# A change to a kernel

A Trainium2 kernel in Tile. Each change is traced through the code before it is run; then its result is given, and at the end why.

## The inputs

From the reference program:

~~~python
D_MODEL = 1024
BATCH = 1
SEQ = 512
DEPTH = 1
GRID_W = 64
CTX_LEN = 256
EPS = 1e-6
N_MOD = 6
SSD_HEADS = 16
SSD_HEAD_DIM = 64
SSD_INNER = SSD_HEADS * SSD_HEAD_DIM
SSD_GROUPS = 2
SSD_REP = SSD_HEADS // SSD_GROUPS
SSD_STATE = 128
SSD_CONV = 5
SSD_CHUNK = 128
SSD_XBC = SSD_INNER + 2 * SSD_GROUPS * SSD_STATE
CONV_DIM = 768
CONV_WIDTH = 31
POOL_DIM = 768
POOL_WINDOWS = (2, 4, 8, 16)
POOL_GROUPS = len(POOL_WINDOWS)
POOL_GROUP_DIM = POOL_DIM // POOL_GROUPS
POOL_OUT_DIM = D_MODEL // POOL_GROUPS
N_BRANCH = 3
FFN_HIDDEN = -(-(8 * D_MODEL) // (3 * 256)) * 256
IN_WIDTHS = (SSD_INNER, SSD_XBC, 2 * SSD_HEADS, 2 * CONV_DIM, POOL_DIM, N_BRANCH * D_MODEL)
IN_DIM = sum(IN_WIDTHS)
SPLIT_POINTS = tuple(int(v) for v in np.cumsum(IN_WIDTHS)[:-1])
kernel_name = 'hybrid_ssd_conformer_pool_dit_block'
_first_inputs = setup_inputs
~~~

The reference program's inputs, by name, type and shape:

~~~text
x: float32 [1, 512, 1024]
c: float32 [1, 1024]
ctx: float32 [1, 256, 1024]
c_ctx: float32 [1024]
w_ada: float32 [1, 1024, 6144]
b_ada: float32 [1, 6144]
norm1_g: float32 [1, 1024]
norm2_g: float32 [1, 1024]
w_in: float32 [1, 1024, 7968]
ssd_conv_w: float32 [1, 5, 1536]
ssd_conv_b: float32 [1, 1536]
ssd_a_log: float32 [1, 2, 16]
ssd_dt_bias: float32 [1, 2, 16]
ssd_d: float32 [1, 16]
ssd_norm_g: float32 [1, 1024]
ssd_w_out: float32 [1, 1024, 1024]
cv_dw_w: float32 [1, 31, 768]
cv_dw_b: float32 [1, 768]
cv_ln_g: float32 [1, 768]
cv_ln_b: float32 [1, 768]
cv_w_out: float32 [1, 768, 1024]
pool_w: float32 [1, 4, 192, 256]
pool_scale: float32 [1, 1024]
w_out: float32 [1, 1024, 1024]
ffn_w_gate: float32 [1, 1024, 2816]
ffn_w_up: float32 [1, 1024, 2816]
ffn_w_down: float32 [1, 2816, 1024]
final_g: float32 [1024]
~~~

## The kernel

This version passes the check below. Parts that the changes do not touch are left out, as marked.

~~~python
from collections import deque
from contextlib import ExitStack, contextmanager
import concourse.bass as bass
import concourse.tile as tile
from concourse import mybir
from concourse._compat import with_exitstack
F32 = mybir.dt.float32
F32R = mybir.dt.float32r
AF = mybir.ActivationFunctionType
ALU = mybir.AluOpType
P = 128
T = 512
TC = 256
KT = 8
EPS = 1e-6
NFF = 22
PLAIN_HEAD = 3
PLAIN_TAIL = 1
NW = 8
NM = 3
GATES_BEFORE_LN = 5
WOUT_HALVED = 3
CONV_STEPS_EARLY = (30, 18)
CONV_STEPS_XBC = (0, 0, 0, 1, 1, 1, 2, 2, 2, 2, 2, 2)
TAILS_KEPT_XBC = (1, 1, 1, 1, 1, 0, 0, 0, 0, 0, 0, 0)
I_CV, I_PL, I_XBC, I_Z, I_G1, I_G0 = 0, 12, 26, 38, 46, 54
VEC_FIELDS = [
    ("b_ada", 48),
    ("norm1_g", 8),
    ("norm2_g", 8),
    ("final_g", 8),
    ("conv_b", 12),
    ("conv_w", 60),
    ("dw_b", 6),
    ("dw_w", 186),
    ("ln_g", 6),
    ("ln_b", 6),
    ("pool_s", 8),
    ("ssd_g", 8),
]
VEC_OFF = {}
_o = 0
for _n, _w in VEC_FIELDS:
    VEC_OFF[_n] = _o
    _o += _w
NVEC = _o
@with_exitstack
def hybrid_block(ctx, tc, x, cx, cck, cc, wad, wada, vec, prm, cst, inv, win, wdt, wcv, wpl, wso, wout, wgu, wdn, out):
    nc = tc.nc
    class Ordered:
        def __init__(self, engine):
            self.engine = engine
        def __getattr__(self, name):
            op = getattr(self.engine, name)
            return lambda *a, **k: tc.keep_in_program_order(op(*a, **k))
    V, S, PE = (Ordered(e) for e in (nc.vector, nc.scalar, nc.tensor))
    per = ctx.enter_context(tc.tile_pool(name="per", bufs=1))
    psum = ctx.enter_context(tc.tile_pool(name="psum", bufs=1, space=bass.MemoryType.PSUM))
    dram = ctx.enter_context(tc.tile_pool(name="dram", bufs=1, space=bass.MemoryType.DRAM))
    uid = [0]
    def nm(s):
        uid[0] += 1
        return f"{s}_{uid[0]}"
    def pt(pool, shape, tag, bufs, dt=F32):
        return pool.tile(shape, dt, tag=tag, name=nm(tag), bufs=bufs)
    def mmp():
        return pt(psum, [P, T], "mm", 3)
    def psp():
        return pt(psum, [P, T], "ps", 4)
    def tmp():
        return pt(per, [P, T], "tmp", 4)
    vec_t = per.tile([P, NVEC], F32, tag="vec", name="vec_t")
    def vc(field, i, n=1):
        o = VEC_OFF[field] + i
        return vec_t[:, o : o + n]
    ident = per.tile([P, P], F32, tag="ident", name="ident")
    inv_t = per.tile([P, 6, 8], F32, tag="inv", name="inv_t")
    prm_t = per.tile([P, 80], F32, tag="prm", name="prm_t")
    junk = per.tile([P, 1], F32, tag="junk", name="junk")
    mean = per.tile([P, P], F32, tag="mean", name="mean")
    V.memset(mean, 1.0 / 1024)
    eps_t = per.tile([P, 1], F32, tag="eps", name="eps_t")
    V.memset(eps_t, EPS)
    mod_l = per.tile([P, 48], F32, tag="modl", name="mod_l")
    mod_c = per.tile([P, 16], F32, tag="modc", name="mod_c")
    m1_l = per.tile([P, 8], F32, tag="m1l", name="m1_l")
    m1_c = per.tile([P, 8], F32, tag="m1c", name="m1_c")
    m2_l = per.tile([P, 8], F32, tag="m2l", name="m2_l")
    neg = per.tile([P, 22], F32, tag="neg", name="neg")
    lng_n, ssg_n, fin_n = neg[:, 0:6], neg[:, 6:14], neg[:, 14:22]
    def load_raw(src, n):
        raw = pt(per, [P, 1024], "wr", 4)
        nc.sync.dma_start(raw[:, :n], src)
        return raw
    def load_unit(src, n=1024, urgent=True):
        raw = load_raw(src, n)
        hi = pt(per, [P, 1024], "whi", 3, F32R)
        lo = pt(per, [P, 1024], "wlo", 3, F32R)
        with tc.high_priority():
            S.copy(hi[:, :n], raw[:, :n])
            if urgent:
                V.tensor_tensor(lo[:, :n], raw[:, :n], hi[:, :n], ALU.subtract)
        if not urgent:
            V.tensor_tensor(lo[:, :n], raw[:, :n], hi[:, :n], ALU.subtract)
        return hi, lo
    def split(dst_hi, dst_lo, src):
        S.copy(dst_hi, src)
        V.tensor_tensor(dst_lo, src, dst_hi, ALU.subtract)
    def mm3(o, w, col, rhs, first, last):
        hi, lo = w
        rh, rl = rhs
        PE.matmul(o, hi[:, col : col + P], rh, start=first, stop=False)
        PE.matmul(o, hi[:, col : col + P], rl, start=False, stop=False)
        PE.matmul(o, lo[:, col : col + P], rh, start=False, stop=last)
    def rnorm(ms, n, r, k=1.0, alloc=tmp):
        y0 = alloc()[:, :n]
        S.activation(y0, ms, AF.Abs_reciprocal_sqrt, bias=eps_t, scale=k)
        a = alloc()[:, :n]
        V.tensor_tensor(a, y0, y0, ALU.mult)
        V.scalar_tensor_tensor(a, ms, EPS / k, a, ALU.add, ALU.mult)
        V.scalar_tensor_tensor(r, a, 3.0 / k, y0, ALU.subtract, ALU.mult)
    def sq_acc(acc, src, first, n, q=None):
        if first:
            S.activation(acc[:, :n], src, AF.Square)
        else:
            q = (tmp() if q is None else q)[:, :n]
            S.activation(q, src, AF.Square)
            V.tensor_tensor(acc[:, :n], acc[:, :n], q, ALU.add)
    ph1 = ExitStack()
    f1 = ph1.enter_context(tc.tile_pool(name="f1", bufs=1))
    def slot_a(dt=F32):
        return pt(f1, [P, 2, T], "A", 3, dt)
    def slot_w(dt=F32, shape=None):
        return pt(f1, shape or [P, T], "W", NW, dt)
    def slot_m(dt=F32, shape=None):
        return pt(f1, shape or [P, T], "M", NM, dt)
    def slot_h(shape, dt=F32):
        return pt(f1, shape, "H", 2, dt)
    def slot_c(dt=F32):
        return pt(f1, [P, 1024], "C5", 4, dt)
    def slot_x(shape):
        return pt(per, shape, "X", 1)
    hh = []
    for t in range(KT):
        hh.append((pt(per, [P, T], "hh", 8, F32R), pt(per, [P, T], "hl", 8, F32R)))
    cck_t = per.tile([P, 48], F32, tag="cck", name="cck_t")
    cct = per.tile([P, KT, 32], F32, tag="cct", name="cct")
    nc.sync.dma_start(cck_t, cck)
    V.memset(cct, 0.0)
    S.activation(cct[:, :, 0:2], cck_t[:, 0:16].rearrange("p (k c) -> p k c", c=2), AF.Silu)
    sel = cck_t[:, 16:48]
    def norm_sum(tiles, n):
        acc = pt(per, [P, T], "sum", 1)
        for t, xt in enumerate(tiles):
            sq_acc(acc, xt, t == 0, n)
        ms = psp()[:, :n]
        PE.matmul(ms, mean, acc[:, :n], start=True, stop=True)
        r = acc[:, :n]
        rnorm(ms, n, r)
        return r
    def make_h(xt, r, m1, s1, hi, lo):
        V.scalar_tensor_tensor(xt, xt, m1, r, ALU.mult, ALU.mult)
        S.activation(xt, xt, AF.Identity, bias=s1)
        split(hi, lo, xt)
    xraw = slot_x([P, 2, KT, 256])
    raws = {}
    def ada_load(i):
        raws[i] = xraw[:, i // 2 % 2] if i % 2 == 0 else slot_h([P, KT, 256])
        nc.sync.dma_start(raws[i], wad[i])
    def first_load(u):
        pre.append((load_raw(win[u], 1024), mmp()))
    keep_warm = pt(psum, [P, 4, P], "y", 1)
    def warm(n):
        for i in range(n):
            PE.matmul(keep_warm[:, i % 4, :], mean, mean, start=True, stop=True)
    def ada_mm(i):
        raw = raws[i]
        o = psp()[:, 0:256]
        for k in range(KT):
            g = slice(32 * (k % 4), 32 * (k % 4) + 32)
            PE.matmul(o[g, :], cct[:, k, :], raw[:, k, :], start=k < 4, stop=k >= 4)
        sb = slot_m()[:, 0:256]
        S.copy(sb, o)
        return sb
    def ada_out(i, sb):
        tp = psp()
        for q in range(2):
            PE.matmul(tp[:, 2 * q : 2 * q + 2], sb[:, q * P : (q + 1) * P], sel[:, 0:2], start=True, stop=True)
        t3 = tp[:, 0:4].rearrange("p (q c) -> p q c", c=2)
        bi = 8 * (1 - i % 2) + i // 2 * 2
        V.tensor_tensor(mod_l[:, bi : bi + 2], t3[:, :, 0], vc("b_ada", bi, 2), ALU.add)
        nc.vector.tensor_tensor(mod_c[:, bi : bi + 2], t3[:, :, 1], vc("b_ada", bi, 2), ALU.add)
        if i % 2 == 0:
            hs = slice(i, i + 2)
            V.scalar_tensor_tensor(m1_l[:, hs], mod_l[:, bi : bi + 2], 1.0, vc("norm1_g", i, 2), ALU.add, ALU.mult)
            V.tensor_scalar(m1_l[:, hs], m1_l[:, hs], -0.5, None, ALU.mult)
    def first(us, ks):
        for u in us:
            for k in ks:
                mm3(pre[u][1], pre[u][0], k * P, hh[k], k == 0, k == KT - 1)
    def first_split(u):
        hi, lo = pt(per, [P, 1024], "whi", 3, F32R), pt(per, [P, 1024], "wlo", 3, F32R)
        split(hi, lo, pre[u][0])
        pre[u] = (hi, lo), pre[u][1]
    def h_scale(*ts):
        for t in ts:
            V.scalar_tensor_tensor(xs[t], xs[t], m1_l[:, t : t + 1], r, ALU.mult, ALU.mult)
    def h_shift(*ts):
        for t in ts:
            s1 = mod_l[:, t : t + 1]
            S.activation(hh[t][0], xs[t], AF.Identity, bias=s1)
        for t in ts:
            s1 = mod_l[:, t : t + 1]
            V.scalar_tensor_tensor(hh[t][1], xs[t], s1, hh[t][0], ALU.add, ALU.subtract)
    def h_full(*ts):
        for t in ts:
            S.activation(xs[t], xs[t], AF.Identity, bias=mod_l[:, t : t + 1])
    def dt_mm(ks, o, h):
        for k in ks:
            g = slice(32 * (k % 4), 32 * (k % 4) + 32)
            hk = h[k] if isinstance(h, list) else h[:, k, :]
            PE.matmul(o[g, :], wdt_t[:, 32 * k : 32 * k + 32], hk, start=k < 4, stop=k >= 4)
    nc.sync.dma_start(vec_t, vec)
    xs, pre = [], []
    ada_load(0)
    for t in range(KT):
        xs.append(slot_w())
        nc.sync.dma_start(xs[t], x[:, t, :])
    ada_load(1)
    first_load(0)
# ... lines 231 to 259 left out
    wdt_t = slot_c()[:, 0:256]
    nc.sync.dma_start(wdt_t, wdt)
    first((0,), (0, 1))
    h_scale(2, 3)
# ... lines 264 to 287 left out
    V, S, PE = nc.vector, nc.scalar, nc.tensor
    pre = [o for _, o in pre]
    V.scalar_tensor_tensor(m1_c, mod_c[:, 8:16], 1.0, vc("norm1_g", 0, 8), ALU.add, ALU.mult)
    V.tensor_scalar(m1_c, m1_c, -0.5, None, ALU.mult)
    nc.sync.dma_start(ident, cst[:, 0, :])
    V.tensor_scalar(lng_n, vc("ln_g", 0, 6), -2.0 / 3, None, ALU.mult)
    V.tensor_scalar(ssg_n, vc("ssd_g", 0, 8), -1.0, None, ALU.mult)
    V.tensor_scalar(fin_n, vc("final_g", 0, 8), -0.5, None, ALU.mult)
    nc.sync.dma_start(inv_t, inv)
    nc.sync.dma_start(prm_t, prm)
    def drain(gen):
        for _ in gen:
            pass
    @contextmanager
    def later(n):
        keep = tc.cur_priority
        tc.cur_priority = keep + n
        yield
        tc.cur_priority = keep
    def win_tile(i, bank=mmp):
        if pre:
            return pre.pop(0)
        w = load_unit(win[i])
        o = bank()
        for k in range(KT):
            mm3(o, w, k * P, hh[k], k == 0, k == KT - 1)
        return o
    mrg = dram.tile([P, KT, 2, T], F32, name="mrg")
    gat = dram.tile([P, KT, 2, T], F32, name="gat")
    zd = dram.tile([P, KT, T], F32, name="zd")
    yd = dram.tile([P, KT, T], F32, name="yd")
    ud = dram.tile([P, 6, T], F32, name="ud")
    cumd = dram.tile([2, 4, 16, P], F32, name="cumd")
    def spill_tile(i, dst, silu):
        o = win_tile(i)
        sp = tmp()
        if silu:
            S.activation(sp, o, AF.Silu)
        else:
            S.copy(sp, o)
        nc.sync.dma_start(dst, sp)
    acc_cv = [slot_a() for _ in range(3)]
    def acv(j):
        return acc_cv[j // 2][:, j % 2, :]
    def conv31(j):
        ins, accs = [], []
        for e in range(2):
            i = 2 * j + e
            u = slot_u()
            nc.sync.dma_start(u, ud[:, i, :])
            S.activation(acv(i), u, AF.Identity, bias=vc("dw_b", i), scale=vc("dw_w", i * 31 + 15))
            ins.append(u.rearrange("p (r w) -> p r w", w=64))
            accs.append(acv(i).rearrange("p (r w) -> p r w", w=64))
        for d in (s * n for n in range(1, 16) for s in (1, -1)):
            o, q = slice(max(0, -d), 64 - max(0, d)), slice(max(0, d), 64 - max(0, -d))
# ... lines 343 to 346 left out
            yield
    convs = deque()
    def conv_steps(n, ins=None):
        with ExitStack() as st:
            st.enter_context(later(100000))
            if ins is not None:
                st.enter_context(tc.issue_after(ins.ins))
            while n and convs:
                if next(convs[0], 0) == 0:
                    convs.popleft()
                else:
                    n -= 1
    def slot_u():
        return pt(f1, [P, T], "U", 2)
# ... lines 361 to 376 left out
    def glu_pair(j):
        for i in (2 * j, 2 * j + 1):
            ob = win_tile(I_CV + 2 * i)
            sg = tmp()
            S.activation(sg, ob, AF.Sigmoid)
            oa = win_tile(I_CV + 2 * i + 1)
            V.tensor_tensor(sg, oa, sg, ALU.mult)
            nc.sync.dma_start(ud[:, i, :], sg)
        convs.append(conv31(j))
    xc = slot_x([P, 4, 1024])
    def pool_tile(i, o, res):
        pad = xc[:, 2 + i % 2, :].rearrange("p (r w) -> p r w", w=64)
        nc.gpsimd.memset(pad[:, 0:4, :], 0.0)
        nc.gpsimd.memset(pad[:, 12:16, :], 0.0)
        u = o.rearrange("p (r w) -> p r w", w=64)
        S.copy(pad[:, 4:12, :], u)
# ... lines 393 to 397 left out
        def shift_add(r0, r1, d):
            V.tensor_tensor(pad[:, r0:r1, :], pad[:, r0:r1, :], pad[:, r0 + d : r1 + d, :], ALU.add)
        def put(sl, src):
            n = sl.stop - sl.start
            V.tensor_tensor(d3[sl], src, inv_t[sl, i, :].unsqueeze(2).to_broadcast([n, 8, 64]), ALU.mult)
# ... lines 403 to 432 left out
        split(hi, lo, dst)
        res.append((hi, lo))
    hc = []
    def ctx_norm():
        x3 = xc[:, 0:2, :].rearrange("p a (t n) -> p (a t) n", n=TC)
        nc.sync.dma_start(x3, cx)
        xs_c = [x3[:, t, :] for t in range(KT)]
        r = norm_sum(xs_c, TC)
        hq = [slot_h([P, 4, 2, TC], F32R) for _ in range(2)]
        for t in range(KT):
            h = hq[t // 4][:, t % 4]
            make_h(xs_c[t], r, m1_c[:, t : t + 1], mod_c[:, t : t + 1], h[:, 0, :], h[:, 1, :])
            hc.append((h[:, 0, :], h.rearrange("p a n -> p (a n)")))
    def pool_all():
        plp, waiting = [], []
        def run_pooled():
            f, m, sg = waiting.pop(0)
            f(m, sg)
        for half in range(2):
            for i in range(3 * half, 3 * half + 3):
                pool_tile(i, win_tile(I_PL + 7 * half + i - 3 * half), plp)
                if waiting:
                    run_pooled()
            praw = load_raw(wpl[half], 1024)
            pw = []
            for e in range(2):
                hi, lo = slot_w(F32R), slot_w(F32R)
                split(hi, lo, praw[:, e * T : (e + 1) * T])
                pw.append((hi, lo))
            def pooled(m, sg, pw=pw):
                oy = psp()
                for q, kt in enumerate(((0, 1), (1, 2), (3, 4), (4, 5))[m // 2]):
                    col = q * 256 + (m % 2) * P
                    mm3(oy, pw[(m // 2) % 2], col, plp[kt], q == 0, q == 1)
                gp = tmp()
                V.scalar_tensor_tensor(gp, oy, vc("pool_s", m), sg, ALU.mult, ALU.mult)
                nc.sync.dma_start(mrg[:, m, 0, :], gp)
            for m in range(4 * half, 4 * half + 4):
                o = win_tile(I_PL + 7 * half + 3 + m - 4 * half)
                sg = tmp()
                S.activation(sg, o, AF.Sigmoid)
                waiting.append((pooled, m, sg))
                if len(waiting) > 1:
                    run_pooled()
        run_pooled()
# ... lines 478 to 489 left out
    dts = f1.tile([P, 6, 32], F32, tag="dts", name="dts")
    dte = f1.tile([P, 14, 32], F32, tag="dte", name="dte")
    wdec = f1.tile([P, 6, 32], F32, tag="wdec", name="wdec")
    tri = slot_w(shape=[P, 4, P])
    nc.sync.dma_start(tri, cst[:, 1:5, :])
    u_inc, l_inc, s_gt, s_lt = (tri[:, i, :] for i in range(4))
    misc = slot_w()
# ... lines 497 to 501 left out
    sbias = f1.tile([P, 4, 32], F32, tag="sbias", name="sbias")
    msk = f1.tile([P, P], mybir.dt.int32, tag="msk", name="msk")
    V.tensor_copy(msk, s_gt)
    def dt_all():
# ... lines 506 to 525 left out
        V.reciprocal(q, q)
        V.tensor_tensor(e, e, q, ALU.mult)
        t2 = slot_w()[:, :n]
        V.tensor_tensor(t2, e, e, ALU.mult)
        V.tensor_scalar(q, t2, 1.0 / 19, None, ALU.mult)
        for c in (17, 15, 13, 11, 9, 7, 5, 3):
            V.scalar_tensor_tensor(q, q, 1.0 / c, t2, ALU.add, ALU.mult)
        V.scalar_tensor_tensor(q, q, 1.0, e, ALU.add, ALU.mult)
        V.tensor_scalar(v, v, 0.0, None, ALU.max)
        V.scalar_tensor_tensor(dts.rearrange("p z c -> p (z c)"), q, 2.0, v, ALU.mult, ALU.add)
        d4 = dts.rearrange("p z (d h) -> p d z h", d=2)
        ea4 = ea.rearrange("p (d h) -> p d h", d=2)
        for d in range(2):
            V.scalar_tensor_tensor(
                dta[:, d], d4[:, d], -1.0, ea4[:, d].unsqueeze(1).to_broadcast([P, 6, 16]), ALU.mult, ALU.mult
            )
            V.tensor_scalar(lnd[:, d], d4[:, d, 0:4], 1e-37, None, ALU.max)
        lflat = misc[:, 192:320]
        S.activation(lflat, lflat, AF.Ln)
        pc = psp()
        p3 = pc[:, :448].rearrange("p (z c) -> p z c", c=32)
        for d, (inc, st) in enumerate(((u_inc, s_gt), (l_inc, s_lt))):
            hs = slice(16 * d, 16 * d + 16)
            PE.matmul(p3[:, 0:4, hs], inc, dta[:, d, 0:4], start=True, stop=True)
            PE.matmul(p3[:, 4:10, hs], st, dta[:, d], start=True, stop=False)
            PE.matmul(p3[:, 8 + d, hs], ones, dta[:, d, 5 - d], start=False, stop=True)
        PE.matmul(
            p3[:, 10:14, :].rearrange("p z (d h) -> p z d h", d=2),
            ones,
            dta[:, :, 0:4].rearrange("p d z h -> p z d h"),
            start=True,
            stop=True,
        )
        S.activation(dte.rearrange("p z c -> p (z c)"), pc[:, :448], AF.Exp)
        V.tensor_tensor(wdec, dts, dte[:, 4:10, :], ALU.mult)
        for d, inc in enumerate((u_inc, l_inc)):
            hs = slice(16 * d, 16 * d + 16)
            V.tensor_tensor(sbias[:, :, hs], lnd[:, d], p3[:, 0:4, hs], ALU.subtract)
            pl = psp()[0:16, :]
            for z in range(4):
                PE.matmul(pl[:, z * P : (z + 1) * P], dta[:, d, z, :], inc, start=z == 0, stop=z == 3)
            row = slot_w()[0:16, :]
            S.copy(row, pl)
            nc.sync.dma_start(cumd[d].rearrange("z h l -> h z l"), row.rearrange("h (z l) -> h z l", l=P))
    dt_all()
    glu_pair(2)
    pool_all()
    bt = f1.tile([P, 2, T], F32, tag="bt", name="bt")
    ct = f1.tile([P, 2, T], F32, tag="ct", name="ct")
    btok = f1.tile([P, 4, 2, P], F32, tag="btok", name="btok")
    btokc = slot_w(shape=[P, 2, 2, P])
    xtok = slot_x([P, 4, 1024])
    pinit = f1.tile([P, 2, 1024], F32, tag="pinit", name="pinit")
    mark = [V.tensor_copy(junk, eps_t)]
    def conv5(i, pad, n):
        a = slot_c()
        S.activation(a[:, 0:n], pad[:, 0:n], AF.Identity, bias=vc("conv_b", i), scale=vc("conv_w", i * 5))
        for k in range(1, 5):
            tap = V.scalar_tensor_tensor(
                a[:, 0:n], pad[:, k : n + k], vc("conv_w", i * 5 + k), a[:, 0:n], ALU.mult, ALU.add
            )
            mark.append(tap)
        return a
    def xbc_tail(i, pad):
        if i >= 10:
            a = conv5(i, pad, T)
            S.activation(ct[:, i - 10, :], a[:, 0:T], AF.Silu)
        elif i >= 8:
            g = i - 8
            a = conv5(i, pad, 772)
            S.activation(bt[:, g, :], a[:, 0:T], AF.Silu)
            S.activation(a[:, 516:772], a[:, 516:772], AF.Silu)
            yield
            tp = psp()
            for z in range(4):
                PE.transpose(tp[:, z * P : (z + 1) * P], bt[:, g, z * P : (z + 1) * P], ident)
            S.copy(btok[:, :, g, :], tp.rearrange("p (z n) -> p z n", n=P))
            tp = psp()
            for z in range(2):
                PE.transpose(tp[:, z * P : (z + 1) * P], a[:, 516 + z * P : 516 + (z + 1) * P], ident)
            S.copy(btokc[:, :, g, :], tp[:, :TC].rearrange("p (z n) -> p z n", n=P))
        else:
            a = conv5(i, pad, 772)
            S.activation(a[:, 0:772], a[:, 0:772], AF.Silu)
            yield
            tp = psp()
            for z in range(4):
                PE.transpose(tp[:, z * P : (z + 1) * P], a[:, z * P : (z + 1) * P], ident)
            S.copy(xtok[:, :, i * P : (i + 1) * P], tp.rearrange("p (z n) -> p z n", n=P))
            tpc = psp()
            for z in range(2):
                PE.transpose(tpc[:, z * P : (z + 1) * P], a[:, 516 + z * P : 516 + (z + 1) * P], ident)
            xw = slot_w(shape=[P, 2, 2, P])
            for d in range(2):
                V.tensor_tensor(
                    xw[:, d, :, :].rearrange("p z (h c) -> p z h c", c=64),
                    tpc[:, :TC].rearrange("p (z h c) -> p z h c", h=2, c=64),
                    wdec[:, 4:6, 16 * d + 2 * i : 16 * d + 2 * i + 2].unsqueeze(3).to_broadcast([P, 2, 2, 64]),
                    ALU.mult,
                )
            st = psp()
            for d in range(2):
                for z in range(2):
                    PE.matmul(
                        st[:, d * P : (d + 1) * P], btokc[:, z, i // 4, :], xw[:, d, z, :], start=z == 0, stop=z == 1
                    )
            S.copy(pinit[:, :, i * P : (i + 1) * P], st[:, :TC].rearrange("p (d n) -> p d n", n=P))
    silb = [None]
    def load_sil(t):
        nc.sync.dma_start(t, cc[0:1, :].to_broadcast([P, 1024]))
        tc.keep_in_program_order(S.activation(t, t, AF.Silu))
        silb[0] = t
    adas = deque()
    for i in range(24):
        adas.append(((2, 4, 3)[i // 8], i % 8))
    loaded = deque()
    def ada_rest(n=99):
        while loaded and n:
            i, raw = loaded.popleft()
            V.tensor_tensor_reduce(raw, raw, silb[0], 1.0, vc("b_ada", i), ALU.mult, ALU.add, mod_l[:, i : i + 1])
            n -= 1
    def ada(n=1):
        for _ in range(n):
            if adas:
                chunk, t = adas.popleft()
                loaded.append((chunk * 8 + t, load_raw(wada[(chunk - 2) * 8 + t], 1024)))
            if len(loaded) > 1 or not adas:
                ada_rest(1)
    load_sil(f1.tile([P, 1024], F32, tag="sil1", name="sil1"))
    tails = []
    for q, i in enumerate((8, 9, 10, 11, 0, 1, 2, 3, 4, 5, 6, 7)):
        w = load_unit(win[I_XBC + q])
        o = mmp()
        for k in range(KT):
            mm3(o, w, k * P, hh[k], k == 0, k == KT - 1)
        pad = slot_c()
        nc.gpsimd.memset(pad[:, 0:2], 0.0)
        nc.gpsimd.memset(pad[:, 514:518], 0.0)
        S.copy(pad[:, 2:514], o)
        if i < 10:
            oc = mmp()
            for k in range(KT):
                ks = slice(k * P, k * P + P)
                PE.matmul(oc, w[0][:, ks], hc[k][1], start=k == 0, stop=False, skip_group_check=True)
                PE.matmul(oc[:, :TC], w[1][:, ks], hc[k][0], start=False, stop=k == KT - 1, skip_group_check=True)
            nc.gpsimd.memset(pad[:, 774:776], 0.0)
            S.copy(pad[:, 518:774], oc[:, :TC])
            V.tensor_tensor(pad[:, 518:774], oc[:, TC:], pad[:, 518:774], ALU.add)
        conv_steps(CONV_STEPS_XBC[q], mark[-1])
        ada(q > 1)
        while len(tails) > TAILS_KEPT_XBC[q]:
            drain(tails.pop(0))
        tails.append(xbc_tail(i, pad))
        next(tails[-1], None)
    for g in tails:
        drain(g)
    msq = f1.tile([P, 2, T], F32, tag="msq", name="msq")
    def ssd_gen(g):
        gs = slice(g * 512, (g + 1) * 512)
        prun = slot_h([P, 4, 512])
        def h3(ap):
            return ap.rearrange("p (h c) -> p h c", c=64)
        def bc(ap):
            return ap.unsqueeze(2).to_broadcast([P, 8, 64])
        def heads(d):
            return slice(16 * d + 8 * g, 16 * d + 8 * g + 8)
        def step(d, z, src, dst):
            xw = slot_w()
            V.tensor_tensor(h3(xw), h3(xtok[:, z, gs]), bc(wdec[:, z, heads(d)]), ALU.mult)
            sp = psp()
            PE.matmul(sp, btok[:, z, g, :], xw, start=True, stop=True)
            V.tensor_tensor(h3(dst), h3(src), bc(dte[:, 10 + z, heads(d)]), ALU.mult)
            V.tensor_tensor(dst, dst, sp, ALU.add)
        pb = {3: pinit[:, 1, gs]}
        for z in (3, 2, 1):
            pb[z - 1] = prun[:, z - 1, :]
            step(1, z, pb[z], pb[z - 1])
        yield
        pf = pinit[:, 0, gs]
        for z in range(4):
            zs = slice(z * P, (z + 1) * P)
            zc = slot_w(shape=[P, 4, P])
            nc.sync.dma_start(zc, zd[:, 4 * g : 4 * g + 4, zs])
            dec = []
            for d in range(2):
                dec.append(pt(f1, [P, 8, P], "E", 4))
                nc.sync.dma_start(
                    dec[d].rearrange("p h l -> p (h l)"),
                    cumd[d : d + 1, z, 8 * g : 8 * g + 8, :].rearrange("d h l -> d (h l)").to_broadcast([P, 1024]),
                )
            cb = psp()
            PE.matmul(cb[:, :P], bt[:, g, zs], ct[:, g, zs], start=True, stop=True)
            cbs = pt(f1, [P, P], "cbs", 1)
            S.copy(cbs, cb[:, :P])
            cbd = pt(f1, [P, 16], "cbd", 2)
            junk = pt(f1, [P, P], "cbj", 1)
            V.tensor_tensor_reduce(junk, cbs, ident, 1.0, 0.0, ALU.mult, ALU.add, cbd[:, 8:9])
            V.scalar_tensor_tensor(
                cbd[:, 0:8], dts[:, z, heads(1)], cbd[:, 8:9], prm_t[:, 64 + 8 * g : 72 + 8 * g], ALU.mult, ALU.add
            )
            xd = slot_w()
            nc.gpsimd.tensor_tensor(h3(xd), h3(xtok[:, z, gs]), bc(cbd[:, 0:8]), ALU.mult)
            v = slot_w()
            yo = psp()
            PE.matmul(yo, ct[:, g, zs], pf, start=True, stop=True)
            V.tensor_tensor(h3(v), h3(yo), bc(dte[:, z, heads(0)]), ALU.mult)
            v2 = slot_w()
            yo = psp()
            PE.matmul(yo, ct[:, g, zs], pb[z], start=True, stop=True)
            V.tensor_tensor(h3(v2), h3(yo), bc(dte[:, z, heads(1)]), ALU.mult)
            V.tensor_tensor(v, v, xd, ALU.add)
            V.tensor_tensor(v, v, v2, ALU.add)
            if z < 3:
                dst = prun[:, 3, :] if z % 2 == 0 else pinit[:, 0, gs]
                step(0, z, pf, dst)
                pf = dst
            y = pt(psum, [P, 4, P], "y", 1)
            for q in range(4):
                PE.matmul(
                    y[:, q, :], v[:, q * P : (q + 1) * P], ident, start=q == 0, stop=False, is_transpose=True
                )
            for d in range(2):
                for j in range(8):
                    c = 16 * d + 8 * g + j
                    S.activation(dec[d][:, j, :], dec[d][:, j, :], AF.Identity, bias=sbias[:, z, c : c + 1])
            wt = dec[0]
            V.copy_predicated(wt, msk.unsqueeze(1).to_broadcast([P, 8, P]), dec[1])
            wf = wt.rearrange("p h l -> p (h l)")
            S.activation(wf, wf, AF.Exp)
            V.tensor_tensor(wt, wt, cbs.unsqueeze(1).to_broadcast([P, 8, P]), ALU.mult)
            for j in range(8):
                PE.matmul(
                    y[64 * (j % 2) : 64 * (j % 2) + 64, j // 2, :],
                    xtok[:, z, g * 512 + j * 64 : g * 512 + j * 64 + 64],
                    wt[:, j, :],
                    start=False,
                    stop=j > 5,
                )
            V.tensor_tensor(zc, y, zc, ALU.mult)
            sq = slot_w(shape=[P, 4, P])
            S.activation(sq, zc, AF.Square)
            V.tensor_tensor(sq[:, 0:2, :], sq[:, 0:2, :], sq[:, 2:4, :], ALU.add)
            V.tensor_tensor(sq[:, 0, :], sq[:, 0, :], sq[:, 1, :], ALU.add)
            ms = psp()
            PE.matmul(ms[:, :P], mean, sq[:, 0, :], start=True, stop=True)
            S.copy(msq[:, g, zs], ms[:, :P])
            nc.sync.dma_start(yd[:, 4 * g : 4 * g + 4, zs], zc)
            yield
    gens = [ssd_gen(0), ssd_gen(1)]
    for g in gens:
        next(g)
    with later(3000):
        for m in range(8):
            spill_tile(I_Z + m, zd[:, m, :], True)
    def gate_tiles(ms):
        for m in ms:
            spill_tile(I_G1 + m, gat[:, m, 1, :], False)
            spill_tile(I_G0 + m, gat[:, m, 0, :], False)
            ada(m % 4 == 3)
    with later(6000):
        gate_tiles(range(GATES_BEFORE_LN))
    conv_steps(1000, mark[-1])
    with later(4000):
        cv_norm()
    with later(7000):
        gate_tiles(range(GATES_BEFORE_LN, 8))
    with later(100000):
        cvy = []
        for j in range(6):
            f = slot_u()
            S.activation(f, acv(j), AF.Silu, bias=vc("ln_b", j), scale=lng_n[:, j : j + 1])
            p = slot_c(F32R) if j < 3 else slot_a(F32R).rearrange("p a b -> p (a b)")
            hi, lo = p[:, 0:T], p[:, T : 2 * T]
            split(hi, lo, f)
            cvy.append((hi, lo))
    with later(9000):
        for m in range(8):
            w = load_unit(wcv[m], 768)
            oc = mmp()
            for k in range(6):
                mm3(oc, w, k * P, cvy[k], k == 0, k == 5)
            sp = tmp()
            S.copy(sp, oc)
            nc.sync.dma_start(mrg[:, m, 1, :], sp)
            ada(m % 2)
    for z in range(4):
        for g in gens:
            next(g)
    tc.cur_priority += 20000
    y_hl = []
    for t in range(KT):
        f = slot_w()
        nc.sync.dma_start(f, yd[:, t, :])
        if t % 4 == 0:
            rnorm(msq[:, t // 4, :], T, msq[:, t // 4, :], 2.0, slot_u)
        V.scalar_tensor_tensor(f, f, ssg_n[:, t : t + 1], msq[:, t // 4, :], ALU.mult, ALU.mult)
        hi, lo = pt(per, [P, T], "hh", 8, F32R), pt(per, [P, T], "hl", 8, F32R)
        split(hi, lo, f)
        y_hl.append((hi, lo))
    mg = []
    for m in range(2):
        a = slot_h([P, 4, T], F32R)
        mg += [(a[:, 0, :], a[:, 1, :]), (a[:, 2, :], a[:, 3, :])]
    for m in range(4):
        mg.append((slot_w(F32R), slot_w(F32R)))
    for m in range(8):
        w = load_unit(wso[m])
        o = mmp()
        for k in range(KT):
            mm3(o, w, k * P, y_hl[k], k == 0, k == KT - 1)
        ga, mo = slot_a(), slot_c().rearrange("p (a b) -> p a b", b=T)
        nc.sync.dma_start(ga, gat[:, m])
        nc.sync.dma_start(mo, mrg[:, m])
        S.activation(ga, ga, AF.Sigmoid)
        V.tensor_tensor(mo[:, 1, :], mo[:, 1, :], ga[:, 1, :], ALU.mult)
        V.tensor_tensor(mo[:, 0, :], mo[:, 0, :], mo[:, 1, :], ALU.add)
        V.tensor_tensor(ga[:, 0, :], o, ga[:, 0, :], ALU.mult)
        V.tensor_tensor(mo[:, 0, :], mo[:, 0, :], ga[:, 0, :], ALU.add)
        mr = mo[:, 0, :]
        split(mg[m][0], mg[m][1], mr)
        ada(1)
        if m == 7:
            ada_rest()
    x1 = slot_x([P, KT, T])
    acc = pt(per, [P, T], "sum", 1)
    halves = (slice(0, T // 2), slice(T // 2, T))
    whole = (slice(0, T),)
    def project(o, ws, rhs, sl):
        n = sum(kn for _, kn in ws)
        q = 0
        for w, kn in ws:
            for k in range(kn):
                mm3(o[:, sl], w, k * P, tuple(a[:, sl] for a in rhs[q]), q == 0, q == n - 1)
                q += 1
    def residual(m, o, gate, base, sl, q, ms=None):
        V.scalar_tensor_tensor(x1[:, m, sl], o[:, sl], gate, base[:, sl], ALU.mult, ALU.add)
        if ms is None:
            sq_acc(acc[:, sl], x1[:, m, sl], m == 0, sl.stop - sl.start, q)
        else:
            S.activation(q[:, sl], x1[:, m, sl], AF.Square)
            PE.matmul(ms, mean, q[:, sl], start=False, stop=True)
    def rms_head(sl):
        ms = psp()[:, : sl.stop - sl.start]
        PE.matmul(ms, mean, acc[:, sl], start=True, stop=False)
        return ms
    def rms_tail(ms, sl):
        rnorm(ms, sl.stop - sl.start, acc[:, sl])
    def wout_tile(m):
        if m % 2 == 0:
            xp.append(slot_a())
            nc.sync.dma_start(xp[-1], x[:, m : m + 2, :])
        return load_unit(wout[m]), mmp()
    xp, up = [], []
    nh = 8 - WOUT_HALVED
    V.scalar_tensor_tensor(m2_l, mod_l[:, 32:40], 1.0, vc("norm2_g", 0, 8), ALU.add, ALU.mult)
    V.tensor_scalar(m2_l, m2_l, -0.5, None, ALU.mult)
    tc.keep_in_program_order(S.activation(junk, eps_t, AF.Abs_reciprocal_sqrt))
    def prescale(m, sl):
        if m % 2 == 0 and sl.start == 0:
            up.append(slot_c())
        u = up[m // 2][:, (m % 2) * T : (m % 2 + 1) * T]
        S.activation(u[:, sl], x1[:, m, sl], AF.Copy, scale=m2_l[:, m : m + 1])
    pair = [wout_tile(m) for m in range(2)]
    for ks in (range(KT - 1), (KT - 1,)):
        for w, o in pair:
            for k in ks:
                mm3(o, w, k * P, mg[k], k == 0, k == KT - 1)
    for m in range(nh):
        if m < 2:
            o = pair[m][1]
        else:
            w, o = wout_tile(m)
            project(o, [(w, KT)], mg, whole[0])
        residual(m, o, mod_l[:, 16 + m : 17 + m], xp[m // 2][:, m % 2, :], whole[0], slot_m())
        prescale(m, whole[0])
    last = [wout_tile(m) for m in range(nh, 8)]
    h2 = [(pt(per, [P, T], "hh", 8, F32R), pt(per, [P, T], "hl", 8, F32R)) for _ in range(KT)]
    def h2_half(ms, sl):
        rms_tail(ms, sl)
        for t in range(KT):
            u = up[t // 2][:, (t % 2) * T : (t % 2 + 1) * T][:, sl]
            s1 = mod_l[:, 24 + t : 25 + t]
            V.tensor_tensor(u, u, acc[:, sl], ALU.mult)
            S.activation(h2[t][0][:, sl], u, AF.Identity, bias=s1)
            V.scalar_tensor_tensor(h2[t][1][:, sl], u, s1, h2[t][0][:, sl], ALU.add, ALU.subtract)
    for sl in halves:
        for m, (w, o) in zip(range(nh, 8), last):
            ms = rms_head(sl) if m == 7 else None
            project(o, [(w, KT)], mg, sl)
            with tc.high_priority():
                residual(m, o, mod_l[:, 16 + m : 17 + m], xp[m // 2][:, m % 2, :], sl, slot_m(), ms)
            prescale(m, sl)
        h2_half(ms, sl)
    tc.keep_in_program_order(S.activation(junk, eps_t, AF.Silu))
    ph1.close()
    f2 = ctx.enter_context(tc.tile_pool(name="f2", bufs=1))
    def ffn_unit(u):
        w = load_unit(wgu[u // 2, :, (u % 2) * 1024 : (u % 2 + 1) * 1024], urgent=u > 2)
        return w, mmp() if u > 2 else psp()
    first = [ffn_unit(u) for u in range(3)]
    for sl in halves:
        for k in range(KT):
            for (hi, _), o in first:
                for i in range(2):
                    PE.matmul(o[:, sl], hi[:, k * P : (k + 1) * P], h2[k][i][:, sl], start=k + i == 0, stop=False)
        for (_, lo), o in first:
            for k in range(KT):
                PE.matmul(o[:, sl], lo[:, k * P : (k + 1) * P], h2[k][0][:, sl], start=False, stop=k == KT - 1)
    hid = []
    def plain(u):
        if u < 3:
            return first[u][1]
        w, o = ffn_unit(u)
        project(o, [(w, KT)], h2, whole[0])
        return o
    def gated(up, sg):
        h = pt(f2, [P, T], "hid", NFF)
        V.tensor_tensor(h, up, sg, ALU.mult)
        hid.append(h)
    def plain_pair(i):
        sg = tmp()
        S.activation(sg, plain(2 * i), AF.Silu)
        gated(plain(2 * i + 1), sg)
    H = T // 2
    left, right = slice(0, H), slice(H, T)
    def half_tiles(k0, sl):
        return [tuple(a[:, sl] for a in h2[k0 + k]) for k in range(4)]
    def quad(tag, bufs, dt=F32):
        return pt(f2, [P, 4, H], tag, bufs, dt)
    def token_sums():
        full = []
        for q in range(4):
            full.append(pt(f2, [P, 2, T], ("shi", "slo")[q % 2], 4))
            for e in range(2):
                V.tensor_tensor(full[q][:, e, :], *h2[2 * q + e], ALU.add)
        made = []
        def put(dst, fn):
            for q in range(2):
                V.tensor_tensor(dst[:, 2 * q : 2 * q + 2, :], *fn(q), ALU.subtract)
            hi, lo = quad("T", 8, F32R), quad("T", 8, F32R)
            split(hi, lo, dst)
            made.append([(hi[:, k, :], lo[:, k, :]) for k in range(4)])
            return dst
        t3 = put(quad("S", 2), lambda q: (full[q + 2][:, :, right], full[q][:, :, right]))
# ... lines 970 to 973 left out
    def fast_pair(i):
        g, u = (load_raw(wgu[i, :, e * 1024 : (e + 1) * 1024], 1024) for e in range(2))
        c = slice(0, T), slice(T, 2 * T)
        sa, sb = pt(f2, [P, 2 * T], "S", 2), pt(f2, [P, 2 * T], "S", 2)
        def parts(src, n, tag=None):
            if tag is None:
                hi, lo = pt(per, [P, 1024], "whi", 3, F32R), pt(per, [P, 1024], "wlo", 3, F32R)
            else:
                hi, lo = pt(f2, [P, 1024], "shi", 4, F32R), pt(f2, [P, 1024], "slo", 4, F32R)
            split(hi[:, :n], lo[:, :n], src)
            return hi, lo
# ... lines 985 to 994 left out
        def product(o, w, base, rhs, first):
            for k in range(4):
                cs = slice(base + k * P, base + (k + 1) * P)
                for n, (x, y) in enumerate(((w[0], 0), (w[0], 1), (w[1], 0))):
                    PE.matmul(
                        o[:, left], x[:, cs], rhs[k][y],
                        start=first and k + n == 0, stop=k == 3 and n == 2, skip_group_check=True,
                    )
        def p1():
            product(b1, wa, 0, x11, True)
            with tc.high_priority():
                S.copy(gt[:, left], b1[:, left])
        def p7():
            product(b2, ws, 0, d3, True)
            with tc.high_priority():
                S.copy(ut[:, right], b2[:, left])
        def p6():
            product(b1, ws, T, d2, False)
            with tc.high_priority():
                S.copy(ut[:, left], b1[:, left])
        def p2():
            product(b3, wa, T, x21, True)
            with tc.high_priority():
                V.tensor_tensor(gt[:, left], gt[:, left], b3[:, left], ALU.add)
                S.activation(gt[:, left], gt[:, left], AF.Silu)
        def p5():
            product(b1, wt, 0, d1, False)
            with tc.high_priority():
                V.tensor_tensor(ut[:, right], ut[:, right], b1[:, left], ALU.add)
        def p4():
            product(b2, wu, 0, d4, False)
            with tc.high_priority():
                V.tensor_tensor(ut[:, left], ut[:, left], b2[:, left], ALU.add)
        def p3():
            product(b1, wt, T, x22, False)
            with tc.high_priority():
                S.activation(gt[:, right], b1[:, left], AF.Silu)
                gated(ut, gt)
# ... lines 1033 to 1039 left out
    load_sil(f2.tile([P, 1024], F32, tag="sil", name="sil_f"))
    adas.extend((5, q) for q in range(8))
    tail = ()
    for i in range(PLAIN_HEAD, NFF - PLAIN_TAIL):
        head, nxt = fast_pair(i)
        for n in range(4):
            head[n]()
            if n < len(tail):
                tail[n]()
        tail = nxt
# ... lines 1050 to 1054 left out
    for q in range(NFF // 2):
# ... lines 1056 to 1058 left out
        for e in range(2):
# ... lines 1060 to 1063 left out
            split(hi, lo, hid[2 * q + e])
            hs.append((hi, lo))
    hid = hs
    acc = pt(per, [P, T], "sum", 1)
    ada(1)
    for m in range(8):
        ada(1)
        o = mmp()
        ws = [(load_unit(wdn[m, :, k0 * P : (k0 + kn) * P], kn * P), kn) for k0, kn in ((0, 8), (8, 8), (16, 6))]
        for sl in halves if m == 7 else whole:
# ... lines 1074 to 1081 left out
            for q in range(4):
# ... lines 1083 to 1085 left out
                )
                nc.sync.dma_start(out[:, 2 * q : 2 * q + 2, sl], ot)
def _layout(inputs):
    import numpy as np
    f = {k: np.asarray(v) for k, v in inputs.items()}
    def ch(v):
        v = np.asarray(v).reshape(-1, P)
        return v.T
    def act(a):
        return np.ascontiguousarray(a.T.reshape(-1, P, a.shape[0]).transpose(1, 0, 2))
    def tiles(w):
        k, n = w.shape
        t = w.reshape(k // P, P, n // P, P).transpose(2, 1, 0, 3)
        return np.ascontiguousarray(t.reshape(n // P, P, k))
# ... lines 1100 to 1107 left out
    d["cc"] = np.ascontiguousarray(np.stack([f["c"][0], f["c_ctx"]]))
    d["wada"] = np.ascontiguousarray(f["w_ada"][0][:, 2048:].T.reshape(32, P, 1024))
    k = np.arange(P)
    cw = f["ssd_conv_w"][0].reshape(5, 12, P).transpose(2, 1, 0).reshape(P, 60)
# ... lines 1112 to 1143 left out
    order += [4896 + i * P for i in range(8)]
    win = np.empty((len(order), P, 1024), np.float32)
    for i, o in enumerate(order):
        win[i] = wt[:, o : o + P].reshape(8, P, P).transpose(1, 0, 2).reshape(P, 1024)
# ... lines 1148 to 1166 left out
_ORDER = [
    "x", "cx", "cck", "cc", "wad", "wada", "vec", "prm", "cst", "inv", "win", "wdt", "wcv", "wpl", "wso", "wout", "wgu", "wdn",
]
def kernel(**inputs):
# ... lines 1171 to 1176 left out
    for name in _ORDER:
        a = np.ascontiguousarray(d[name])
        arrays[f"in_{name}_dram"] = a
        args.append(
            nc.dram_tensor(f"in_{name}_dram", a.shape, mybir.dt.from_np(a.dtype), kind="ExternalInput").ap()
        )
    args.append(nc.dram_tensor("out_0_dram", (P, KT, T), F32, kind="ExternalOutput").ap())
# ... lines 1184 to 1189 left out
~~~

## The check

Each version is built for the chip and then run in the instruction-level simulator with its race detector on. The run must end, and the outputs must be finite and agree with the reference within bounds. A version can fail by a data race, a semaphore race, a deadlock, NaN or inf, wrong values, a read of memory that it has not written, or a refusal by the build. The simulator fills memory that was never written with NaN and refuses most reads of bytes that still belong to an earlier tile. Tile gives a tile its slot at its first write; tiles of one tag take their slots in the order in which the code first writes them, while other ready work may be reordered; a deadlock over slots is found when the kernel is built.

## Change 1, to the kernel above

~~~diff
--- before.py
+++ after.py
@@ -89,7 +89,7 @@
     neg = per.tile([P, 22], F32, tag="neg", name="neg")
     lng_n, ssg_n, fin_n = neg[:, 0:6], neg[:, 6:14], neg[:, 14:22]
     def load_raw(src, n):
-        raw = pt(per, [P, 1024], "wr", 4)
+        raw = pt(per, [P, 1024], "wr", 3)
         nc.sync.dma_start(raw[:, :n], src)
         return raw
     def load_unit(src, n=1024, urgent=True):
@@ -638,19 +638,19 @@
     adas = deque()
     for i in range(24):
         adas.append(((2, 4, 3)[i // 8], i % 8))
-    loaded = deque()
-    def ada_rest(n=99):
-        while loaded and n:
-            i, raw = loaded.popleft()
+    loaded = []
+    def ada_rest():
+        while loaded:
+            i, raw = loaded.pop()
             V.tensor_tensor_reduce(raw, raw, silb[0], 1.0, vc("b_ada", i), ALU.mult, ALU.add, mod_l[:, i : i + 1])
-            n -= 1
     def ada(n=1):
         for _ in range(n):
+            ada_rest()
             if adas:
                 chunk, t = adas.popleft()
-                loaded.append((chunk * 8 + t, load_raw(wada[(chunk - 2) * 8 + t], 1024)))
-            if len(loaded) > 1 or not adas:
-                ada_rest(1)
+                raw = pt(per, [P, 1024], "ar", 1)
+                nc.gpsimd.dma_start(raw, wada[(chunk - 2) * 8 + t])
+                loaded.append((chunk * 8 + t, raw))
     load_sil(f1.tile([P, 1024], F32, tag="sil1", name="sil1"))
     tails = []
     for q, i in enumerate((8, 9, 10, 11, 0, 1, 2, 3, 4, 5, 6, 7)):
@@ -672,7 +672,7 @@
             S.copy(pad[:, 518:774], oc[:, :TC])
             V.tensor_tensor(pad[:, 518:774], oc[:, TC:], pad[:, 518:774], ALU.add)
         conv_steps(CONV_STEPS_XBC[q], mark[-1])
-        ada(q > 1)
+        ada(q > 3)
         while len(tails) > TAILS_KEPT_XBC[q]:
             drain(tails.pop(0))
         tails.append(xbc_tail(i, pad))
@@ -781,7 +781,7 @@
         for m in ms:
             spill_tile(I_G1 + m, gat[:, m, 1, :], False)
             spill_tile(I_G0 + m, gat[:, m, 0, :], False)
-            ada(m % 4 == 3)
+            ada(m % 2)
     with later(6000):
         gate_tiles(range(GATES_BEFORE_LN))
     conv_steps(1000, mark[-1])
@@ -834,8 +834,8 @@
         for k in range(KT):
             mm3(o, w, k * P, y_hl[k], k == 0, k == KT - 1)
         ga, mo = slot_a(), slot_c().rearrange("p (a b) -> p a b", b=T)
-        nc.sync.dma_start(ga, gat[:, m])
-        nc.sync.dma_start(mo, mrg[:, m])
+        nc.gpsimd.dma_start(ga, gat[:, m])
+        nc.gpsimd.dma_start(mo, mrg[:, m])
         S.activation(ga, ga, AF.Sigmoid)
         V.tensor_tensor(mo[:, 1, :], mo[:, 1, :], ga[:, 1, :], ALU.mult)
         V.tensor_tensor(mo[:, 0, :], mo[:, 0, :], mo[:, 1, :], ALU.add)
@@ -843,7 +843,7 @@
         V.tensor_tensor(mo[:, 0, :], mo[:, 0, :], ga[:, 0, :], ALU.add)
         mr = mo[:, 0, :]
         split(mg[m][0], mg[m][1], mr)
-        ada(1)
+        ada(m < 7)
         if m == 7:
             ada_rest()
     x1 = slot_x([P, KT, T])
~~~

### Trace

1. Hunks, in order.
 - `load_raw`: tag `wr` in pool `per`, bufs 4 to 3.
 - `ada_rest`/`ada`: `loaded` becomes a list. Each call first drains, then loads into a new tag `ar` (1 slot, [128,1024] F32) by `nc.gpsimd.dma_start`.
 - xbc loop: `ada(q > 1)` becomes `ada(q > 3)`.
 - `gate_tiles`: `ada(m % 4 == 3)` becomes `ada(m % 2)`.
 - wso loop: the loads of `ga` and `mo` move to gpsimd, and `ada(1)` becomes `ada(m < 7)`.

2. Space. One `wr` slot is 1024 × 4 = 4096 bytes per partition, and one `ar` slot is also 4096. Pool `per` changes by −4096 + 4096 = 0 bytes, so nothing new has to fit.

3. Can three `wr` slots starve a user? `load_unit` writes `raw`, then `S.copy` and the subtract read it, and nothing holds it afterwards. `fast_pair` makes two raws before its splits: two of three. `pool_all` holds one `praw`. The opening `first_load` calls hold raws until `first_split`, and each also takes an `mmp()` bank from three, but the number of calls lies in omitted lines. The printed calls show only unit 0, so this stays unsettled and carries no finding. In the passing code pending ada raws also sat in `wr` (up to two around a call); now they do not, so the steady-state weight stream keeps three slots for itself.

4. Can the single `ar` slot deadlock? Trip 1 (q = 4): `loaded` is empty, and (2,0) is loaded to `ar`. Trip 2 (q = 5): `ada_rest` emits `V.tensor_tensor_reduce(raw, raw, silb[0], ...)` on (2,0), and only then does the new tile's DMA write `ar`. The reader of the old tile therefore precedes the first write of the next in program order. The reduce needs `raw`, `silb[0]` and `vec_t`, none of which depends on a later `ar` tile. The `later(...)` blocks change priority without adding a dependency from reduce to next load. No cycle follows.

5. Is the gpsimd DMA legal and ordered? It moves F32 DRAM to F32 SBUF, with no cast, transpose or PSUM. The Trainium skill's DMA page allows plain copies from GpSimd, and warns that two DMAs are not ordered by a queue: only the completion semaphore orders them. For `nc.gpsimd.dma_start(ga, gat[:, m])`, the writers are `nc.sync.dma_start(dst, sp)` in `spill_tile` into `gat`, a pool tile whose accesses Tile tracks; Tile emits the wait across engines. The same holds for `mrg`, written in `pooled` and the wcv loop. `ga` and `mo` keep their shapes [P,2,T]. Closed.

6. Is the overwritten `raw` a hazard? The reduce writes its product into `raw` and its sum into `mod_l[:, i:i+1]`. The next DMA into `ar` waits for the old tile's release, which depends on that reduce. Closed.

7. Does the reduced set of calls still load all chunks? `adas` starts with 24 entries, `((2, 4, 3)[i // 8], i % 8)`. A call `ada(True)` or `ada(1)` loads exactly one.
 Before the change: q = 2..11 gives 10; gates m = 3, 7 give 2; wcv m = 1, 3, 5, 7 gives 4; wso m = 0..7 gives 8. The total is 24, matching the list.
 After: q = 4..11 gives 8; gates `range(5)` give m = 1, 3 and `range(5, 8)` give m = 5, 7, so 4; wcv gives 4; wso m = 0..6 gives 7. The total is 8 + 4 + 4 + 7 = 23.
 One entry is left over.

8. Which entry is it? Calls 1–8 take chunk 2 (columns 16–23), calls 9–16 take chunk 4 (columns 32–39), and calls 17–23 take (3,0) to (3,6), columns 24–30. At wso m = 6, (3,6) is loaded. At m = 7, `ada(m < 7)` is `ada(False)` and runs no trip, then `ada_rest()` reduces only (3,6). Entry (3,7), which is column 31, has been neither loaded nor reduced.

9. Is column 31 written by anything else before use? `ada_out` writes `mod_l[:, bi : bi + 2]` with `bi = 8 * (1 - i % 2) + i // 2 * 2`. For i = 0..7 that is columns 8–15 and 0–7. No printed memset covers `mod_l`, and its tag `modl` has one slot and one tile. `cv_norm` is partly left out, but the printed calls of the passing code already totalled 24, so nothing there has to supply a call.

10. Is column 31 read? `h2_half` has `s1 = mod_l[:, 24 + t : 25 + t]`; at t = 7 this is column 31. `S.activation(h2[t][0][:, sl], u, AF.Identity, bias=s1)` reads it, and so does the following `V.scalar_tensor_tensor`. Both belong to the first half, before the FFN. The other readers before the FFN are safe: `m2_l` reads columns 32–39 (done by call 17's drain), and `residual` there reads 16–23.

11. Could the later calls supply it? `adas.extend((5, q) for q in range(8))` appends behind the leftover, so (3,7) would be loaded by an FFN-stage call. That write of column 31 is later in program order than the reads in `h2_half`, so Tile holds it behind them as a write after read. It cannot rescue the read.

12. Does the tail show the same shortfall? The printed calls there are one `ada(1)` and eight in the m loop, nine in all. With nine entries queued, the ninth call loads (5,7) and no printed line drains it, so column 47 would be unwritten too. The omitted lines of that stage may alter this, and it comes later in any case.

13. Weighing. Slots, space, DMA ordering and operand legality close on the printed lines, apart from the unseen opening loads. The count does not close: 23 calls against 24 entries, on every schedule. The first failure forecast is the read of `mod_l[:, 31:32]`, never written, as a bias in `h2_half` at t = 7. The simulator's fill there is NaN, so NaN in `h2[7]` would be the consequence, but the unwritten read is the fault itself and comes first.

Verdict before the run: it reads memory that it has not written, or goes out of bounds (chance of passing: 4 in 100).

### Result

The version read memory that it had not written, or went out of bounds.

~~~text
RuntimeError: Attempt to read data for sbuf tensor mod_l_72 (id: 13) accessed memory that's uninitialized
~~~

## Trying a fix

Steps 7 to 10 found it: `mod_l_72` is the `mod_l` tile, whose column 31 belongs to the one of 24 entries that 23 calls leave. One more call is needed; `ada(q > 2)` supplies it and keeps `ada(m < 7)`, and it cures step 12's tail too.

~~~diff
--- before.py
+++ after.py
@@ -673,5 +673,5 @@
             V.tensor_tensor(pad[:, 518:774], oc[:, TC:], pad[:, 518:774], ALU.add)
         conv_steps(CONV_STEPS_XBC[q], mark[-1])
-        ada(q > 3)
+        ada(q > 2)
         while len(tails) > TAILS_KEPT_XBC[q]:
             drain(tails.pop(0))
~~~

The calls become 9 + 4 + 4 + 7 = 24. Call 24, at wso m = 6, loads (3,7), and `ada_rest()` at m = 7 reduces it before `h2_half`. The FFN stage then queues eight entries for nine printed calls, the ninth draining (5,7). No slot or byte is added. The remaining risk is the three `wr` slots in the omitted opening lines, though the run built and reached a read. Chance of passing: 92 in 100.

The patched version passed the check.

The pass confirms that one more trip at q = 3 closes the unwritten read, and that three `wr` slots and one `ar` slot build; the patched version was not run on a chip. The patch cures the fault. It gives up one step of the later start that `ada(q > 3)` set. Restoring `ada(1)` in the wso loop would also make 24 trips. No hunk was tested alone.

## Why change 1 failed

Each `ada` trip takes one entry while any is left, so a column of `mod_l` that this queue feeds is written before its reader only if the trips ahead of that reader reach the column's entry and its load is drained. The rule on unwritten memory comes from the stated check and the message; the count comes from the code. Before the change, 10 + 2 + 4 + 8 trips gave 24.

A chip is harmed as well: by the code, column 31 has not been computed, so old SBUF bytes would be used as the shift (not run).

The trace in hindsight. The forecast was right. Step 7 decided it, and steps 8 to 11 carried it to column 31 and `h2_half`. Step 10's "Both belong to the first half" is false if it means the token halves: `h2_half(ms, sl)` runs for each `sl in halves`, so both reads occur in both halves; the first is in the first half. Step 9 is false where it says that `cv_norm` is "partly left out": only its call is printed and its whole definition is left out, which does not change the count of printed calls. Step 9's "For i = 0..7" rests on left-out calls of `ada_out`, and step 3's doubt on left-out `first_load` calls; the patched version keeps `wr` at 3 and builds, which settles that doubt. The second fault, in step 12, is absent from the patched version on the printed lines: eight queued entries meet nine calls, and the ninth drains (5,7).

To carry over. When a change alters call conditions that feed a work queue, add up the trips of every call site against the queue's length, and check that each entry, the last one included, is both loaded and reduced before its result is first read.
